# A change to a kernel

A Trainium2 kernel in Tile. Each change is traced through the code before it is run; then its result is given, and at the end why.

## The inputs

From the reference program:

~~~python
D_MODEL = 1024
BATCH = 1
SEQ = 1024
DEPTH = 2
DEC_BATCH = 1
DEC_SEQ = 32
PAST_LEN = 512
CHUNK = 64
Q_BLOCK = 128
N_MIXERS = 2
N_SSD = (DEPTH + 1) // 2
N_SB = DEPTH // 2
SSD_EXPAND = 2
D_INNER = SSD_EXPAND * D_MODEL
SSD_HEADDIM = 64
SSD_HEADS = D_INNER // SSD_HEADDIM
SSD_GROUPS = 8
SSD_HPG = SSD_HEADS // SSD_GROUPS
SSD_STATE = 128
SSD_CONV = 4
CONV_DIM = D_INNER + 2 * SSD_GROUPS * SSD_STATE
D_IN_PROJ = 2 * D_INNER + 2 * SSD_GROUPS * SSD_STATE + SSD_HEADS
SB_HEADS = 16
SB_HEADDIM = D_MODEL // SB_HEADS
SB_SCALE = 1.0 / math.sqrt(SB_HEADDIM)
D_FF = 4 * D_MODEL
EPS = 1e-6
kernel_name = 'hybrid_ssd_stickbreaking_stream_step'
_first_inputs = setup_inputs
_narrow_inputs = setup_inputs
~~~

The reference program's inputs, by name, type and shape:

~~~text
x_prompt: float32 [1, 1024, 1024]
x_sample: float32 [1, 32, 1024]
state_ssm: float32 [1, 1, 32, 64, 128]
state_conv: float32 [1, 1, 3, 4096]
cache_k: float32 [1, 1, 512, 16, 64]
cache_v: float32 [1, 1, 512, 16, 64]
norm_mix: float32 [2, 1024]
norm_mlp: float32 [2, 1024]
ssd_in_w: float32 [1, 1024, 6176]
ssd_conv_w: float32 [1, 4, 4096]
ssd_conv_b: float32 [1, 4096]
ssd_dt_bias: float32 [1, 32]
ssd_a_log: float32 [1, 32]
ssd_d: float32 [1, 32]
ssd_norm_w: float32 [1, 2048]
ssd_out_w: float32 [1, 2048, 1024]
sb_qkv_w: float32 [1, 1024, 3072]
sb_q_gain: float32 [1, 64]
sb_k_gain: float32 [1, 64]
sb_out_w: float32 [1, 1024, 1024]
mlp_up: float32 [2, 1024, 4096]
mlp_down: float32 [2, 4096, 1024]
~~~

## The kernel

This version passes the check below. Parts that the changes do not touch are left out, as marked.

~~~python
from contextlib import ExitStack
import concourse.bass as bass
import concourse.tile as tile
from concourse import mybir
from concourse._compat import with_exitstack
F32 = mybir.dt.float32
F32R = mybir.dt.float32r
BF16 = mybir.dt.bfloat16
AF = mybir.ActivationFunctionType
ALU = mybir.AluOpType
PSUM = bass.MemoryType.PSUM
D = 1024
SEQ = 1024
DEC = 32
T = SEQ + DEC
KD = D // 128
NG = 3
GW = T // NG
GRP = [slice(g * GW, (g + 1) * GW) for g in range(NG)]
EPS = 1e-6
PAST = 512
C_ONES = 0
C_BLK = 128
C_ID = 256
C_MASK = 384
C_NMIX = 512
C_NMLP = C_NMIX + 16
C_CW = C_NMLP + 16
C_CB = C_CW + 128
C_SC = C_CB + 32
C_DTB = C_SC + 96
C_AL = C_DTB + 1
C_DS = C_AL + 1
C_NW = C_DS + 16
C_QG = C_NW + 16
C_KG = C_QG + 1
C_HALF = C_KG + 1
NC_COLS = C_HALF + 4
def weave(main, side, lead=0):
    n, m = len(main), len(side)
    j = 0
    for i, f in enumerate(main):
        f()
        want = max(i + 1 - lead, 0) * m // (n - lead)
        while j < want:
            side[j]()
            j += 1
    while j < m:
        side[j]()
        j += 1
def late(make, n):
    box = []
    def go(i):
        if i == 0:
            box.extend(make())
            assert len(box) == n, len(box)
        box[i]()
    return [lambda i=i: go(i) for i in range(n)]
@with_exitstack
def hybrid_step(ctx: ExitStack, tc: tile.TileContext, xt, cst, cbf, w_in, w_out, w_up0, w_dn0, w_qkv, w_o,
                w_up1, w_dn1, ssm0, ck, cv, y_o, pssm_o, sssm_o, conv_o, pk_o, v_o):
    nc = tc.nc
    ve, sc, gp, te = nc.vector, nc.scalar, nc.gpsimd, nc.tensor
    dma = nc.sync.dma_start
    cp = ctx.enter_context(tc.tile_pool(name="cp", bufs=1))
    ap = ctx.enter_context(tc.tile_pool(name="ap", bufs=1))
    wp = ctx.enter_context(tc.tile_pool(name="wp", bufs=1))
    hx = ctx.enter_context(tc.tile_pool(name="hx", bufs=1))
    dp = ctx.enter_context(tc.tile_pool(name="dp", bufs=1, space=bass.MemoryType.DRAM))
    cs = cp.tile([128, NC_COLS], F32, name="cs", tag="cs")
    cb16 = cp.tile([128, 320], BF16, name="cb16", tag="cb16")
# ... lines 72 to 74 left out
    def col(c, n=1):
        return cs[:, c:c + n]
    rstd = ap.tile([128, T], F32, name="rstd", tag="rstd")
    xg = {}
    rota = {"ws": [0, 1], "wh": [0, 1, 2], "wl": [0, 1, 2]}
    def wtile(kind, dt, name):
        n = rota[kind].pop(0)
        rota[kind].append(n)
        return wp.tile([128, 1024], dt, name=f"{kind}_{name}", tag=f"{kind}{n}")
    def load_w(src, name):
        st = wtile("ws", F32, name)
        dma(st, src)
        return split_w(st, name)
    def split_w(st, name):
        hi = wtile("wh", F32R, name)
        lo = wtile("wl", F32R, name)
        sc.activation(hi, st, AF.Copy)
        ve.tensor_tensor(lo, st, hi.bitcast(F32), op=ALU.subtract)
        return hi, lo
    def gemm(src, xs, pp, evac, name, f0=0, w=None, tag="g", gmajor=False, mid=None, step=4):
        box = {}
        nk = len(xs)
        def start():
            box["w"] = w() if callable(w) else load_w(src, name)
            box["ps"] = [pp.tile([128, 512], F32, name=f"ps_{name}_{g}", tag=tag) for g in range(NG)]
# ... lines 100 to 114 left out
        def gstep(g, k0):
            if k0 == 0:
                if g == 0:
                    box["w"] = w() if callable(w) else load_w(src, name)
                box["ps"] = pp.tile([128, 512], F32, name=f"ps_{name}_{g}", tag=tag)
# ... lines 120 to 130 left out
        return [lambda k=k: kstep(k) for k in range(nk)]
    def run(thunks):
        for f in thunks:
            f()
    def xsplit(d, x, gain, name):
        h = ap.tile([128, T], F32R, name=f"xh_{name}", tag=f"xh{d}")
        l = ap.tile([128, T], F32R, name=f"xl_{name}", tag=f"xl{d}")
        if gain is None:
            sc.activation(h, x, AF.Copy)
            ve.tensor_tensor(l, x, h.bitcast(F32), op=ALU.subtract)
        else:
            sc.activation(h, x, AF.Copy, scale=gain)
            ve.scalar_tensor_tensor(l, x, gain, h.bitcast(F32), op0=ALU.mult, op1=ALU.subtract)
        xg[d] = (h, l)
    def newton(pss, n, out, m):
        for g, ps in enumerate(pss):
            ve.tensor_scalar(m[:, GRP[g]], ps[:, :GW], 1.0 / n, EPS, op0=ALU.mult, op1=ALU.add)
        rsqrt((m, out))
    def rsqrt(*pairs):
        for m, out in pairs:
            sc.activation(out, m, AF.Ln)
        for m, out in pairs:
            sc.activation(out, out, AF.Exp, scale=-0.5)
        for m, out in pairs:
            ve.scalar_tensor_tensor(m, m, -0.5, out, op0=ALU.mult, op1=ALU.mult)
            ve.tensor_tensor(m, m, out, op=ALU.mult)
            ve.scalar_tensor_tensor(out, m, 1.5, out, op0=ALU.add, op1=ALU.mult)
    def colsum(pp, tag, lhs, x, name):
        out = []
        for g in range(NG):
            ps = pp.tile([128, 512], F32, name=f"ss_{name}{g}", tag=tag)
            te.matmul(ps[:, :GW], lhs, x[:, GRP[g]], start=True, stop=True)
            out.append(ps)
        return out
    class Norm:
        def __init__(self, gain_col, tp, name, tag="sq", bufs=2):
            self.tp, self.name, self.gain, self.tag, self.bufs = tp, name, gain_col, tag, bufs
            self.n = 0
        def scratch(self, name):
            return self.tp.tile([128, T], F32, name=f"{name}_{self.name}", tag=self.tag, bufs=self.bufs)
        def add(self, d, x, sq=None, add=None):
            xsplit(d, x, col(self.gain + d), f"{self.name}{d}")
            if self.n == 0:
                self.acc = self.tp.tile([128, T], F32, name=f"acc_{self.name}", tag="acc", bufs=1)
            s = self.scratch(f"sq{d}") if self.n else self.acc
            if sq is gp:
                gp.tensor_tensor(s, x, x, op=ALU.mult)
            else:
                sc.activation(s, x, AF.Square)
            if self.n:
                (add or (ve if self.n == KD - 1 else gp)).tensor_tensor(self.acc, self.acc, s, op=ALU.add)
            self.n += 1
        def finish(self, pp, tag="g"):
            newton(colsum(pp, tag, ones, self.acc, self.name), D, rstd, self.acc)
    def ssd_layer():
        acs_d = dp.tile([32, T], F32, name="acs_d", tag="acs_d")
        een_d = dp.tile([32, 9], F32, name="een_d", tag="een_d")
        yn_d = dp.tile([16, 128, T], F32, name="yn_d", tag="yn_d")
        st = ExitStack()
        with st:
            sp = st.enter_context(tc.tile_pool(name="sp", bufs=1))
            qp = st.enter_context(tc.tile_pool(name="qp", bufs=2))
            first = ExitStack()
            pg = first.enter_context(tc.tile_pool(name="p0", bufs=6, space=PSUM))
            p1 = first.enter_context(tc.tile_pool(name="p1", bufs=2, space=PSUM))
            pa = None
            pre = [sp.tile([128, T + 6], F32, name=f"pre{i}", tag=f"pre{i}") for i in range(2)]
# ... lines 198 to 201 left out
            for d in range(KD):
                x = hx.tile([128, T], F32, name=f"x0_{d}", tag=f"h{d}")
# ... lines 204 to 208 left out
            SW = 288
            dtT = sp.tile([128, 9, 32], F32, name="dtT", tag="dtT")
            ddT = sp.tile([128, 9, 32], F32, name="ddT", tag="ddT")
            naT = sp.tile([128, 9, 32], F32, name="naT", tag="naT")
            een = sp.tile([128, 32, 9], F32, name="een", tag="een")
            def P32(n):
                return qp.tile([128, SW], F32, name=n, tag=n, bufs=1)
            v, dt, u, s, s2, q, acs, rs = (P32(n) for n in ("dtv", "dt", "dtu", "dts", "dts2", "dtq", "acs", "rs"))
            ve.memset(v[:, 256:SW], 0.0)
            def dt_evac(g, ps):
                t0, t1 = g * GW, (g + 1) * GW
                for sg in range(5):
                    lo, hi = max(256 * sg, t0), min(256 * sg + 256, t1, T)
                    if lo < hi:
                        p0, c0 = (32 * sg, lo - 256 * sg) if sg < 4 else (0, lo - 768)
                        ve.tensor_tensor(v[p0:p0 + 32, c0:c0 + hi - lo], ps[96:128, lo - t0:hi - t0],
                                         rstd[96:128, lo:hi], op=ALU.mult)
            def dt_chain():
                na = qp.tile([128, 1], F32, name="na", tag="na", bufs=1)
# ... lines 228 to 246 left out
                ee = qp.tile([128, 3], F32, name="ee", tag="ee", bufs=1)
# ... lines 248 to 262 left out
            def dt_tokens():
                for src, dst, scl, n in ((dt, dtT, 1.0, "dt"), (s, ddT, 1.0, "dd"), (acs, naT, -1.0, "na")):
                    ps = pg.tile([128, 512], F32, name=f"tp_{n}", tag="g")
                    for c in range(2):
                        te.transpose(ps[:, 128 * c:128 * c + 128], src[:, 128 * c:128 * c + 128], ident)
                    te.transpose(ps[0:32, 256:288], src[0:32, 256:SW], ident[0:32, 0:32])
                    sc.activation(dst[:, 0:8, :].rearrange("p (s c) h -> p c s h", c=2),
                                  ps[:, 0:256].rearrange("p (c s h) -> p c s h", c=2, h=32), AF.Copy, scale=scl)
                    sc.activation(dst[0:32, 8, :], ps[0:32, 256:288], AF.Copy, scale=scl)
            cwh = sp.tile([128, 160], F32, name="cwh", tag="cwh")
            sc.activation(cwh, cs[:, C_CW:C_CW + 160], AF.Copy, scale=0.5)
            cvo = sp.tile([128, 32, 6], F32, name="cvo", tag="cvo")
            slots = {}
            cnt = [0]
            def conv_tile(g, kind):
# ... lines 278 to 282 left out
                def evac(gi, ps):
                    lo, hi = gi * GW, (gi + 1) * GW
                    if hi <= SEQ:
                        ve.tensor_tensor(p[:, 3 + lo:3 + hi], ps, rstd[:, GRP[gi]], op=ALU.mult)
                    else:
                        n = SEQ - lo
                        ve.tensor_tensor(p[:, 3 + lo:3 + SEQ], ps[:, :n], rstd[:, lo:SEQ], op=ALU.mult)
                        ve.tensor_tensor(p[:, 6 + SEQ:], ps[:, n:], rstd[:, SEQ:], op=ALU.mult)
                        post()
                def post():
                    gp.tensor_copy(p[:, 3 + SEQ:6 + SEQ], cs[:, C_SC + 3 * ct:C_SC + 3 * ct + 3])
                    gp.tensor_copy(cvo[:, ct, 0:3], p[:, SEQ:SEQ + 3])
                    gp.tensor_copy(cvo[:, ct, 3:6], p[:, T + 3:T + 6])
                    n = SEQ + 3 + DEC
                    a = qp.tile([128, T + 6], F32, name=f"cv_{g}{kind}", tag="cv", bufs=2)
                    w = [cwh[:, 4 * ct + i:4 * ct + i + 1] for i in range(4)]
# ... lines 299 to 301 left out
                    o = hx.tile([128, T], F32, name=f"s_{g}{kind}", tag=f"h{4 * (g % 2) + slot}")
                    ve.scalar_tensor_tensor(o[:, :SEQ], p[:, 3:3 + SEQ], w[3], a[:, :SEQ], op0=ALU.mult, op1=ALU.add)
                    ve.scalar_tensor_tensor(o[:, SEQ:], p[:, 6 + SEQ:], w[3], a[:, SEQ + 3:n], op0=ALU.mult, op1=ALU.add)
                    sc.activation(a[:, :T], o, AF.Tanh)
                    ve.scalar_tensor_tensor(o, a[:, :T], 1.0, o, op0=ALU.add, op1=ALU.mult)
                    slots[g, kind] = o
                return gemm(w_in[fi], [xg[k] for k in range(KD)], pg, evac, f"i{fi}", gmajor=pa is not None)
            def z_tile(g, j):
                fi = 6 * g + 4 + j
                box = {}
                def slot():
                    if g == 7:
                        return hx.tile([128, T], F32, name=f"z_{g}{j}", tag=f"h{j}")
                    return qp.tile([128, T], F32, name=f"z_{g}{j}", tag=f"z{j}", bufs=1)
                def evac(gi, ps):
                    if gi == 0:
                        box["z"] = slot()
                    z = box["z"]
                    ve.scalar_tensor_tensor(z[:, GRP[gi]], ps, 0.5, rstd[:, GRP[gi]], op0=ALU.mult, op1=ALU.mult)
                    if gi == NG - 1:
                        t = qp.tile([128, T + 6], F32, name=f"zt_{g}{j}", tag="cv", bufs=2)
                        sc.activation(t[:, :T], z, AF.Tanh)
                        ve.scalar_tensor_tensor(z, t[:, :T], 1.0, z, op0=ALU.add, op1=ALU.mult)
                        slots[g, f"z{j}"] = z
                return gemm(w_in[fi], [xg[k] for k in range(KD)], pg, evac, f"i{fi}", gmajor=True)
            def scan_thunks(g):
                out = []
                box = {}
                def stage_a(c):
                    w = 128 if c < 8 else 32
                    tk = slice(128 * c, 128 * c + w)
                    B, C, x0, x1 = (slots[g, k] for k in ("B", "C", "x0", "x1"))
                    ab = qp.tile([128, 4, 128], F32, name=f"ab_{g}_{c}", tag="ab", bufs=3)
                    dma(ab[:, :, :w], acs_d[4 * g:4 * g + 4, tk].partition_broadcast(128))
                    A = pa.tile([128, 512], F32, name=f"pa_{g}_{c}", tag="pa", bufs=2)
                    te.matmul(A[0:w, 0:w], B[:, tk], C[:, tk], start=True, stop=True)
                    te.transpose(A[0:w, 128:256], x0[:, tk], ident)
                    te.transpose(A[0:w, 256:384], x1[:, tk], ident)
                    te.transpose(A[0:w, 384:512], B[:, tk], ident)
                    cbm = qp.tile([128, 128], F32, name=f"cbm_{g}_{c}", tag="cbm")
                    ve.tensor_tensor(cbm[0:w, :w], A[0:w, 0:w], cs[0:w, C_MASK:C_MASK + w], op=ALU.mult)
                    L = qp.tile([128, 4, 128], F32, name=f"L_{g}_{c}", tag="L")
# ... lines 344 to 348 left out
                    xd = qp.tile([128, 2, 256], F32, name=f"xd_{g}_{c}", tag="xd")
                    xv = A[0:w, 128:384].rearrange("p (h d) -> p h d", d=64)
                    for i, src in enumerate((dtT, ddT)):
                        ve.tensor_tensor(xd[0:w, i, :].rearrange("p (h d) -> p h d", d=64), xv,
                                         src[0:w, c, 4 * g:4 * g + 4, None].to_broadcast([w, 4, 64]), op=ALU.mult)
                    bt = qp.tile([128, 128], F32, name=f"bt_{g}_{c}", tag="bt")
                    sc.activation(bt[0:w, :], A[0:w, 384:512], AF.Copy)
                    if c > 0:
                        sc.activation(ab[:, :, :w], ab[:, :, :w], AF.Exp)
# ... lines 358 to 360 left out
                def stage_b(c):
                    w = 128 if c < 8 else 32
                    tk = slice(128 * c, 128 * c + w)
                    L, xd, bt, ce = box.pop(c)
                    if c == 8:
                        h = qp.tile([128, 256], F32, name=f"h0_{g}", tag="hst", bufs=3)
                        dma(h, ssm0[g])
                    elif c == 0:
                        h = None
                    else:
                        h = box["h"]
                    Bp = pa.tile([128, 512], F32, name=f"pb_{g}_{c}", tag="pb", bufs=2)
                    te.matmul(Bp[:, 256:512], bt[0:w, :], xd[0:w, 1, :], start=True, stop=True)
                    for hd in range(4):
                        o = Bp[64 * (hd % 2):64 * (hd % 2) + 64, 128 * (hd // 2):128 * (hd // 2) + w]
                        te.matmul(o, xd[0:w, 0, 64 * hd:64 * hd + 64], L[0:w, hd, :w], start=True, stop=(h is None))
                        if h is not None:
                            te.matmul(o, h[:, 64 * hd:64 * hd + 64], ce[:, hd, :w], start=False, stop=True)
                    hn = qp.tile([128, 256], F32, name=f"h_{g}_{c}", tag="hst", bufs=3)
                    if h is None:
                        ve.tensor_copy(hn, Bp[:, 256:512])
                    else:
                        ht = qp.tile([128, 256], F32, name=f"ht_{g}_{c}", tag="ht", bufs=1)
# ... lines 384 to 391 left out
                    if c == 7:
                        dma(pssm_o[g], hn)
                    if c == 8:
                        dma(sssm_o[g], hn)
                for c in range(9):
                    out.append(lambda c=c: stage_a(c))
                    if c > 0:
                        out.append(lambda c=c: stage_b(c - 1))
                out.append(lambda: stage_b(8))
                return out
            def gate(g):
                ys = [slots[g, f"x{j}"] for j in range(2)]
                box = {}
                def scratch(n):
                    return qp.tile([128, T + 6], F32, name=f"{n}_{g}", tag="cv", bufs=2)[:, :T]
                def a():
                    box["s"] = [scratch(f"gs{j}") for j in range(2)]
                    for j in range(2):
                        gp.tensor_tensor(ys[j], ys[j], slots[g, f"z{j}"], op=ALU.mult)
                        sc.activation(box["s"][j], ys[j], AF.Square)
                    gp.tensor_tensor(box["s"][0], box["s"][0], box["s"][1], op=ALU.add)
                def b():
                    newton(colsum(pa, "pb", ones, box["s"][0], f"g{g}"), 256, box["s"][1], box["s"][0])
                def c():
                    for j in range(2):
                        ve.scalar_tensor_tensor(ys[j], ys[j], col(C_NW + 2 * g + j), box["s"][1],
                                                op0=ALU.mult, op1=ALU.mult)
                        dma(yn_d[2 * g + j], ys[j])
                return [a, b, c]
            run(gemm(None, [xg[k] for k in range(KD)], pg, dt_evac, "dt", w=lambda: w48, mid=lambda: nm.finish(p1)))
            run(conv_tile(0, "B"))
            run(conv_tile(0, "C"))
            dt_chain()
            run(conv_tile(0, "x0"))
            run(conv_tile(0, "x1"))
            dt_tokens()
            first.close()
            pg = st.enter_context(tc.tile_pool(name="pg", bufs=4, space=PSUM, reuse_waits="tile"))
            pa = st.enter_context(tc.tile_pool(name="pa", bufs=2, space=PSUM, reuse_waits="tile"))
            for g in range(8):
# ... lines 432 to 441 left out
                weave(main, side, 4)
            dma(conv_o, cvo)
            gt = gate(7)
            gt[0]()
            X = load_x(xt, (2, 3, 4, 5, 0, 1, 6, 7))
            main = []
            for b in range(2):
                main += late(lambda b=b: down_block(w_out[b], load_o(yn_d, b, sp, lambda i: f"pre{i % 2}", 1), X, pg,
                                                    f"o{b}", gmajor=True), 24)
            run(main[:5] + gt[1:2] + main[5:10] + gt[2:] + main[10:])
        return yn_d, X
    def mlp_pools(st, stp, name):
        mp = st.enter_context(tc.tile_pool(name=f"mp{name}", bufs=2, reuse_waits="tile"))
        pp = stp.enter_context(tc.tile_pool(name=f"pp{name}", bufs=8, space=PSUM, reuse_waits="tile"))
        return mp, pp
    def accum(X, d, name, scaled=None, add=None):
        def f(g, ps):
            if scaled:
                v = scaled.tile([128, GW], F32, name=f"sx_{name}{d}{g}", tag="v", bufs=3)
                ve.tensor_tensor(v, ps, rstd[:, GRP[g]], op=ALU.mult)
                add.tensor_tensor(X[d][:, GRP[g]], X[d][:, GRP[g]], v, op=ALU.add)
            else:
                ve.tensor_tensor(X[d][:, GRP[g]], X[d][:, GRP[g]], ps, op=ALU.add)
        return f
    def down_block(src, xs, X, pp, name, done=None, gmajor=False, step=4, scaled=None, add=None, take=None):
        out = []
        box = {}
        def weights(dpair, j):
            if j == 0:
                box["w"] = take() if take else load_w(src[dpair], f"{name}_{dpair}")
            return box["w"]
        for dpair in range(4):
            for j in range(2):
                d = 2 * dpair + j
                out += gemm(None, xs, pp, accum(X, d, name, scaled, add), f"{name}_{d}", f0=128 * j,
                            w=lambda dpair=dpair, j=j: weights(dpair, j), gmajor=gmajor, step=step)
                if done:
                    out.append(lambda d=d: done(d))
        return out
    def mlp(X, nm, w_up, w_dn, mp, pp, name, done):
        mids = {}
        def up(f):
            def evac(g, ps):
                if g == 0:
                    mids[f] = (mp.tile([128, T], F32R, name=f"mh_{name}{f}", tag="mh", bufs=6),
                               mp.tile([128, T], F32R, name=f"ml_{name}{f}", tag="ml", bufs=6))
                h, l = mids[f]
                v = mp.tile([128, GW], F32, name=f"v_{name}{f}{g}", tag="v", bufs=3)
                sc.activation(v, ps, AF.Relu)
                sc.activation(h[:, GRP[g]], v, AF.Square)
                gp.tensor_tensor(v, v, v, op=ALU.mult)
                ve.tensor_tensor(l[:, GRP[g]], v, h[:, GRP[g]].bitcast(F32), op=ALU.subtract)
            run(gemm(w_up[f], [xg[k] for k in range(KD)], pp, evac, f"u{name}{f}"))
        for f in range(6):
            up(f)
            if f == 1:
                nm.finish(pp)
                sc.activation(rstd, rstd, AF.Square)
        for b in range(8):
            run(down_block(w_dn[b], [mids[4 * b + i] for i in range(4)], X, pp, f"d{name}{b}",
                           done if b == 7 else None, scaled=mp, add=gp if b < 7 else ve))
            for f in range(4 * b + 6, min(4 * b + 10, 32)):
                up(f)
    def attention(o_d, x_d, aa, pp, close_pp, k0):
        at = aa.enter_context(tc.tile_pool(name="at", bufs=1, reuse_waits="tile"))
        pools = {}
        xs = [xg[k] for k in range(KD)]
        data = {}
        extras = []
        done = [0]
# ... lines 512 to 516 left out
        def fetch():
            if todo:
                src, name = todo.pop(0)
                st = wtile("ws", F32, name)
                dma(st, src)
                staged.append((st, name))
        def split():
            if staged:
                ready.append(split_w(*staged.pop(0)))
                fetch()
        def later(n, *fs):
            extras.extend((done[0] + n, f) for f in fs)
            extras.sort(key=lambda e: e[0])
        def take(n=10):
            later(n, split)
            return ready.pop(0)
        h = [(hx, f"h{i}") for i in range(8)]
        w = [(wp, f"{kind}{i}") for kind, i in spare]
        places = h[:5] + w[:1] + h[5:] + w[1:] + [(at, "qx")]
        def operand(hp, n, name):
            pool, tag = places[n + 6 * (hp % 2)]
            return pool.tile([128, SEQ], F32R, name=name, tag=tag)
        def project(hp, j, first=False):
            box = {"r": k0}
            nm = f"{'kqv'[j]}{hp}"
            def stat_tile(shape, name):
                return (pools["w"].tile(shape, F32, name=name, tag="w") if pools else
                        pp.tile(shape, F32, name=name, tag="g"))
            def evac(g, ps):
                if j == 1:
                    q_evac(g, ps)
                else:
                    if g == 0:
                        box["r"] = at.tile([128, T], F32, name=f"raw_{nm}", tag="raw", bufs=2)
                    ve.tensor_tensor(box["r"][:, GRP[g]], ps, rstd[:, GRP[g]], op=ALU.mult)
                if g == NG - 1:
                    parts = (kparts, qparts, vparts)[j]()
                    if first:
                        data[hp, j, "parts"] = [f for _, f in parts]
                    else:
                        for n, f in parts:
                            later(n, f)
            def q_evac(g, ps):
                if g == 0:
                    box["sq"] = at.tile([128, T], F32, name=f"sq_{nm}", tag="sqq", bufs=1)
                    data[hp, j] = [tuple(operand(hp, n + hd, f"q_{nm}{hd}{n}") for n in (2, 4)) for hd in range(2)]
                    qs = at.tile([128, 2 * DEC], F32, name=f"qs_{hp}", tag="qs", bufs=2)
                    gp.memset(qs, 0.0)
                    data[hp, "qs"] = qs
                sc.activation(box["sq"][:, GRP[g]], ps, AF.Square)
                n = min(GW, SEQ - g * GW)
                t = slice(g * GW, g * GW + n)
                for hd, (h, l) in enumerate(data[hp, j]):
                    a, b = (slice(64 * i, 64 * i + 64) for i in (hd, 1 - hd))
                    sc.activation(h[a, t], ps[a, :n], AF.Copy)
                    ve.tensor_tensor(l[a, t], ps[a, :n], h[a, t].bitcast(F32), op=ALU.subtract)
                    if g == NG - 1:
                        ve.tensor_scalar(data[hp, "qs"][a, DEC * hd:DEC * hd + DEC], ps[a, n:], col(C_QG)[a], None,
                                         op0=ALU.mult)
                        dma(h[b].bitcast(F32), h[a].bitcast(F32))
                        dma(l[b].bitcast(F32), l[a].bitcast(F32))
            def vparts():
                r = box["r"]
                V = at.tile([128, 9, 128], F32, name=f"V_{hp}", tag="V", bufs=2)
                data[hp, "V"] = V
                def tr(c0, n):
                    ps = stat_tile([128, 4, 128], f"vt_{hp}{c0}")
                    w = 32 if c0 == 8 else 128
                    for c in range(c0, c0 + n):
                        te.transpose(ps[0:w, c - c0, :], r[:, 128 * c:128 * c + w], ident)
                    sc.activation(V[0:w, c0:c0 + n, :], ps[0:w, :n, :], AF.Copy)
                    if c0 == 8:
                        data[hp, "ready"] = True
                return [(0, lambda: dma(v_o[hp], r)), (2, lambda: tr(0, 4)), (3, lambda: tr(4, 4)), (4, lambda: tr(8, 1))]
            def qparts():
                m, t = (at.tile([128, 17], F32, name=f"{n}_{nm}", tag=n, bufs=2) for n in ("qm", "qt"))
                sn = at.tile([128, 2, 17], F32, name=f"qn_{nm}", tag="qn", bufs=2)
                gp.memset(m, 1.0)
                def stat():
                    ps = stat_tile([128, 512], f"ss_{nm}")
                    for c in range(8):
                        te.matmul(ps[:, 2 * c:2 * c + 2], box["sq"][:, 128 * c:128 * c + 128], blk[:, 0:128:64],
                                  start=True, stop=True)
                    for hd in range(2):
                        te.matmul(ps[32 * hd:32 * hd + 32, 16:17], box["sq"][:, SEQ:], blk[:, 64 * hd:64 * hd + 1],
                                  start=True, stop=True)
                    for r, c in ((128, slice(0, 16)), (64, slice(16, 17))):
                        ve.scalar_tensor_tensor(m[0:r, c], ps[0:r, c], 1.0 / 64, em[0:r, c], op0=ALU.mult, op1=ALU.add)
                def norm():
                    rsqrt((m, t), data[hp, 0, "rms"])
                    for i, f in enumerate((-0.125, 0.125)):
                        ve.tensor_scalar(sn[:, i, :], t, f, None, op0=ALU.mult)
                    data[hp, "scale"] = sn
                return [(2, stat), (3, norm)] + [(11 + i, f) for i, f in enumerate(data[hp, 0, "rest"])]
            def kparts():
                r = box["r"]
                m = at.tile([128, T], F32, name=f"sq_{nm}", tag="sq", bufs=1)
                rs = at.tile([128, T], F32, name=f"rs_{nm}", tag="rs", bufs=1)
                def stat(g):
                    ps = stat_tile([128, 512], f"ss_{nm}{g}")
                    te.matmul(ps[:, :GW], blk, m[:, GRP[g]], start=True, stop=True)
                    ve.tensor_scalar(m[:, GRP[g]], ps[:, :GW], 1.0 / 64, EPS, op0=ALU.mult, op1=ALU.add)
                def rest(hd):
                    if hd == 0:
                        ve.scalar_tensor_tensor(r, r, col(C_KG), rs, op0=ALU.mult, op1=ALU.mult)
                        dma(pk_o[hp], r)
                        ks = at.tile([128, DEC], F32, name=f"ks_{hp}", tag="ks", bufs=2)
                        ve.tensor_copy(ks, r[:, SEQ:])
                        data[hp, "ks"] = ks
                        data[hp, 0] = []
                    a, b = (slice(64 * i, 64 * i + 64) for i in (hd, 1 - hd))
                    h = operand(hp, hd, f"k_{nm}{hd}")
                    sc.activation(h[a], r[a, :SEQ], AF.Copy, scale=col(C_QG)[a])
                    ve.scalar_tensor_tensor(h[b], r[a, :SEQ], col(C_QG)[a], h[a].bitcast(F32),
                                            op0=ALU.mult, op1=ALU.subtract)
                    data[hp, 0].append(h)
                data[hp, 0, "rms"] = (m, rs)
                data[hp, 0, "rest"] = [lambda: rest(0), lambda: rest(1)]
                return [(1, lambda: sc.activation(m, r, AF.Square))] + [(3 + g, lambda g=g: stat(g)) for g in range(NG)]
            if hp == j == 0:
                return [f for _, f in kparts()]
            return gemm(None, xs, pp if first else pools["g"], evac, nm, w=(lambda: ready.pop(0)) if first else take,
                        gmajor=not first, step=1)
        def stick(z, W, np_, nm, sn):
            p = at.tile([128, SEQ], F32, name=f"p_{nm}", tag="p", bufs=2)
            b = at.tile([128, SEQ], F32, name=f"b_{nm}", tag="b", bufs=3)
            for t, f in ((p, 0), (b, 1)):
                c = 0
                for ps, w in z:
                    sc.activation(t[0:np_, c:c + w], ps[0:np_, :w], AF.Sigmoid, scale=sn[0:np_, f])
                    c += w
            ve.tensor_tensor_scan(p[0:np_, 1:W][:, ::-1], p[0:np_, 1:W][:, ::-1], p[0:np_, 1:W][:, ::-1], 1.0,
                                  op0=ALU.mult, op1=ALU.bypass)
            gp.tensor_tensor(b[0:np_, 0:W - 1], b[0:np_, 0:W - 1], p[0:np_, 1:W], op=ALU.mult)
            return b
        class Unit:
            def __init__(self, hp, i, h):
                self.hp, self.i, self.h = hp, i, h
                self.cost = 0.375 * (i + 1) + 0.1
                self.pieces = [(c0, min(4, i + 1 - c0)) for c0 in range(0, i + 1, 4)]
                self.ps, self.wt = {}, {}
            def scores(self):
                hp, i, h = self.hp, self.i, self.h
                k, (qh, ql) = data[hp, 0][h], data[hp, 1][h]
                W = 128 * (i + 1)
                nz = 1 if W <= 512 else 2
                n = W // nz
                qb = slice(128 * i, 128 * i + 128)
                zs = []
                for pc in range(nz):
                    z = pools["z"].tile([128, 512], F32, name=f"z_{hp}{i}{h}{pc}", tag="z")
                    nn = max(n, 256)
                    kc = slice(pc * n, pc * n + nn)
                    te.matmul(z[:, :nn], qh[:, qb], k[:, kc], start=True, stop=False)
                    te.matmul(z[:, :nn], ql[:, qb], k[:, kc], start=False, stop=(pc < nz - 1))
                    if pc == nz - 1:
                        te.matmul(z[:, n - 128:n], cb16[:, 0:128], cb16[:, 128:256], start=False, stop=True)
                    zs.append((z, n))
                self.b = stick(zs, W, 128, f"{hp}{i}{h}", data[hp, "scale"][:, :, 2 * i + h:2 * i + h + 1])
            def transposes(self, c0, n):
                nm = f"{self.hp}{self.i}{self.h}{c0}"
                ps = pools["w"].tile([128, 4, 128], F32, name=f"wt_{nm}", tag="w")
                for c in range(n):
                    te.transpose(ps[:, c, :], self.b[:, 128 * (c0 + c):128 * (c0 + c) + 128], ident)
                wt = at.tile([128, 4, 128], F32, name=f"wts_{nm}", tag="wt", bufs=4)
                if c0 == 0:
                    sc.activation(wt[:, :n, :], ps[:, :n, :], AF.Copy)
                else:
                    ve.tensor_copy(wt[:, :n, :], ps[:, :n, :])
                self.wt[c0] = wt
            def products(self, c0, n):
                hp, i, h = self.hp, self.i, self.h
                V = data[hp, "V"]
                if h == 0 and c0 == 0:
                    data[hp, "o"] = pools["o"].tile([128, 512], F32, name=f"o_{hp}{i}", tag="o")
                o = data[hp, "o"]
                for c in range(n):
                    te.matmul(o[64 * h:64 * h + 64, :128], V[:, c0 + c, 64 * h:64 * h + 64], self.wt[c0][:, c, :],
                              start=(c0 + c == 0), stop=(c0 + c == i))
                if h == 1 and c0 + n == i + 1:
                    O = at.tile([128, 128], F32, name=f"O_{hp}{i}", tag="O", bufs=2)
                    sc.activation(O, o[:, :128], AF.Copy)
                    dma(o_d[hp, :, 128 * i:128 * i + 128], O)
        class Sample:
            cost = 4.0
            pieces = [(0, 5)]
            def __init__(self, hp):
                self.hp = hp
            def scores(self):
                hp = self.hp
                k = at.tile([128, PAST], F32, name=f"ck_{hp}", tag="ck", bufs=1)
                dma(k, ck[hp])
                self.cv = at.tile([128, 4, 128], F32, name=f"cv_{hp}", tag="cvs", bufs=1)
                dma(self.cv, cv[hp])
                z0 = pools["z"].tile([128, 512], F32, name=f"zs_{hp}", tag="z")
                z1 = pools["z"].tile([128, 512], F32, name=f"zt_{hp}", tag="z")
                qs = data[hp, "qs"]
                te.matmul(z0[0:64, :PAST], qs, k, start=True, stop=True)
                te.matmul(z1[0:64, :DEC], qs, data[hp, "ks"], start=True, stop=False)
                te.matmul(z1[0:64, :DEC], cb16[:, 0:64], cb16[:, 256:288], start=False, stop=True)
                self.b = stick([(z0, PAST), (z1, DEC)], PAST + DEC, 64, f"s{hp}",
                               data[hp, "scale"][:, :, 16:17])
            def transposes(self, c0, n):
                hp = self.hp
                ps = pools["w"].tile([128, 8, 64], F32, name=f"wt_s{hp}", tag="w")
                for c in range(5):
                    w = 128 if c < 4 else DEC
                    te.transpose(ps[0:w, c, :], self.b[0:64, 128 * c:128 * c + w], ident[0:64, 0:64])
                self.wt = at.tile([128, 5, 64], F32, name=f"wts_s{hp}", tag="wt", bufs=4)
                sc.activation(self.wt[:, 0:4, :], ps[:, 0:4, :], AF.Copy)
                sc.activation(self.wt[0:DEC, 4, :], ps[0:DEC, 4, :], AF.Copy)
            def products(self, c0, n):
                hp, wt = self.hp, self.wt
                o = pools["o"].tile([128, 512], F32, name=f"o_s{hp}", tag="o")
                for c in range(4):
                    te.matmul(o[:, :64], self.cv[:, c, :], wt[:, c, :], start=(c == 0), stop=False)
                te.matmul(o[:, :64], data[hp, "V"][0:DEC, 8, :], wt[0:DEC, 4, :], start=False, stop=True)
                O = at.tile([128, DEC], F32, name=f"Os_{hp}", tag="Os", bufs=2)
                for h in range(2):
                    r = slice(64 * h, 64 * h + 64)
                    sc.activation(O[r], o[r, DEC * h:DEC * h + DEC], AF.Copy)
                dma(o_d[hp, :, SEQ:], O)
        fetch()
        split()
        with tc.manual_schedule(engines={mybir.EngineType.PE, mybir.EngineType.Activation}):
            kp = project(0, 0, True)
            run(project(0, 1, True))
            kp[0]()
            split()
            ps = pp.tile([128, 512], F32, name="ps_em", tag="g")
            for c in range(8):
                te.matmul(ps[:, 2 * c:2 * c + 2], rstd[0:1, 128 * c:128 * c + 128], ones[0:1, 0:2], start=True, stop=True)
            for hd in range(2):
                te.matmul(ps[32 * hd:32 * hd + 32, 16:17], rstd[0:1, SEQ:], ones[0:1, 0:1], start=True, stop=True)
            em = at.tile([128, 17], F32, name="em", tag="em")
            gp.memset(em, 1.0)
            for r, c in ((128, slice(0, 16)), (64, slice(16, 17))):
                sc.activation(em[0:r, c], ps[0:r, c], AF.Square, scale=EPS ** -0.5)
            ve.reciprocal(em, em)
            gv = project(0, 2, True)
            qp = data[0, 1, "parts"]
            run(gv[:1] + kp[1:] + qp[:2] + [split] + gv[1:])
            run(qp[2:])
            run(project(1, 0, True) + [split])
            close_pp()
            for n, b in (("g", 2), ("z", 3), ("w", 2), ("o", 1)):
                pools[n] = aa.enter_context(tc.tile_pool(name=f"at{n}", bufs=b, space=PSUM, reuse_waits="tile"))
        for n, f in enumerate(data[1, 0, "parts"]):
            later(3 + n, f)
        units = []
        for hp in range(8):
            units += [Sample(hp)] + [Unit(hp, i, h) for i in range(8) for h in range(2)]
        per = len(units) // 8
        STEP = 0.447
        X = []
        steps = []
        for hp in range(1, 8):
            for h, j in ((hp, 1), (hp, 2), (hp + 1, 0)):
                if h < 8:
                    steps += late(lambda h=h, j=j: project(h, j), NG * KD)
        def fill(n):
            for _ in range(n):
                if extras and extras[0][0] <= done[0]:
                    extras.pop(0)[1]()
                if steps:
                    steps.pop(0)()
                    done[0] += 1
        prev = None
        def out(u):
            while (u.hp, "ready") not in data:
                extras.pop(0)[1]()
            for pc in u.pieces:
                u.products(*pc)
        with tc.manual_schedule(engines={mybir.EngineType.PE, mybir.EngineType.Activation}):
            units[0].scores()
            units[1].scores()
            first = data[0, 2, "parts"]
            run(first[:3])
            later(2, first[3])
            for hp in range(8):
                mine = units[per * hp:per * hp + per]
                if hp < 7:
                    share = round(len(steps) / (7 - hp))
                else:
                    X += load_x(x_d, range(8))
                    steps += down_block(None, load_o(o_d, 0, at, "raw", 2), X, pools["g"], "p0", gmajor=True, step=1,
                                        take=lambda: take(20))
                    share = 60
                given, spent = 0, 0.0
                total = sum(u.cost for u in mine) + STEP * share
                for n, u in enumerate(mine):
                    if per * hp + n + 2 < len(units):
                        units[per * hp + n + 2].scores()
                    spent += u.cost
                    want = round((total * (n + 1) / per - spent) / STEP)
                    k = max(0, min(want, share) - given)
                    if n == per - 1:
                        k = share - given
                    given += k
                    fill(k // 2)
                    for pc in u.pieces:
                        u.transposes(*pc)
                    fill(k - k // 2)
                    if prev:
                        out(prev)
                    prev = u
            fill(4)
            out(prev)
            while steps or extras:
                fill(1)
        for kind, n in spare:
            rota[kind].append(n)
        return X
    def load_x(src, order):
        X = [hx.tile([128, T], F32, name=f"X_{src.tensor.name}{d}", tag=f"h{order[d]}") for d in range(KD)]
        for d in range(KD):
            dma(X[d], src[d])
        return X
    def load_o(src, b, tp, tag, bufs=2, mids=False):
        xs = []
        for i in range(4):
            y = tp.tile([128, T], F32, name=f"yl_{tp.name}{b}{i}", tag=tag(i) if callable(tag) else tag, bufs=bufs)
            dma(y, src[4 * b + i])
            if mids:
                xs.append((tp.tile([128, T], F32R, name=f"yh_{tp.name}{b}{i}", tag="mh", bufs=6),
                           tp.tile([128, T], F32R, name=f"yo_{tp.name}{b}{i}", tag="ml", bufs=6)))
                sc.activation(xs[i][0], y, AF.Copy)
                ve.tensor_tensor(xs[i][1], y, xs[i][0].bitcast(F32), op=ALU.subtract)
            else:
                xsplit(4 * (b % 2) + i, y, None, f"y{b}{i}")
                xs.append(xg[4 * (b % 2) + i])
        return xs
    yn_d, X = ssd_layer()
    x_d = dp.tile([KD, 128, T], F32, name="x_d", tag="x_d")
    o_d = dp.tile([KD, 128, T], F32, name="o_d", tag="o_d")
    stp = ExitStack()
    with ExitStack() as st:
        mp, pp = mlp_pools(st, stp, "a")
        nm = Norm(C_NMLP, mp, "n1")
        nm2 = Norm(C_NMIX + 8, mp, "n2")
        for b in range(2, 4):
            run(down_block(w_out[b], load_o(yn_d, b, mp, "sq", mids=b == 3), X, pp, f"o{b}",
                           (lambda d: nm.add(d, X[d])) if b == 3 else None))
        def done(d):
            dma(x_d[d], X[d])
            nm2.add(d, X[d])
        mlp(X, nm, w_up0, w_dn0, mp, pp, "a", done)
        k0 = hx.tile([128, T], F32, name="raw_k0", tag="h6")
        run(gemm(w_qkv[0], [xg[k] for k in range(KD)], pp,
                 lambda g, ps: ve.tensor_tensor(k0[:, GRP[g]], ps, rstd[:, GRP[g]], op=ALU.mult), "k0",
                 mid=lambda: nm2.finish(pp)))
    with ExitStack() as st:
        X = attention(o_d, x_d, st, pp, stp.close, k0)
    with ExitStack() as st:
        mp, pp = mlp_pools(st, st, "b")
        nm = Norm(C_NMLP + 8, mp, "n3")
        run(down_block(w_o[1], load_o(o_d, 1, mp, "sq", mids=True), X, pp, "p1", lambda d: nm.add(d, X[d])))
        mlp(X, nm, w_up1, w_dn1, mp, pp, "b", lambda d: dma(y_o[d], X[d]))
def _layout(i):
    import ml_dtypes
    import numpy as np
    def tiles(w, kt, fw):
        k, f = w.shape
        a = w.reshape(k // (128 * kt), kt, 128, f // fw, fw).transpose(0, 3, 2, 1, 4)
        return np.ascontiguousarray(a.reshape(k // (128 * kt), f // fw, 128, kt * fw))
    def cols(v):
        return v.reshape(-1, 128).T
# ... lines 884 to 897 left out
    c[:, C_DTB] = np.tile(i["ssd_dt_bias"][0], 4)
    c[:, C_AL] = np.tile(i["ssd_a_log"][0], 4)
    c[:, C_DS:C_DS + 16] = cols(np.repeat(i["ssd_d"][0], 64))
    c[:, C_NW:C_NW + 16] = cols(i["ssd_norm_w"])
    c[:, C_QG] = np.tile(i["sb_q_gain"][0], 2)
    c[:, C_KG] = np.tile(i["sb_k_gain"][0], 2)
# ... lines 904 to 927 left out
_INS = ["xt", "cst", "cbf", "w_in", "w_out", "w_up0", "w_dn0", "w_qkv", "w_o", "w_up1", "w_dn1", "ssm0", "ck", "cv"]
_OUTS = {"y": (KD, 128, T), "pssm": (8, 128, 256), "sssm": (8, 128, 256), "conv": (128, 32, 6),
         "pk": (8, 128, T), "v": (8, 128, T)}
def kernel(**inputs):
# ... lines 932 to 937 left out
    for n in _INS:
        arrays[f"in_{n}"] = lay[n]
        args.append(nc.dram_tensor(f"in_{n}", lay[n].shape, mybir.dt.from_np(lay[n].dtype), kind="ExternalInput").ap())
    for n, s in _OUTS.items():
        args.append(nc.dram_tensor(f"out_{n}", s, F32, kind="ExternalOutput").ap())
# ... lines 943 to 946 left out
def _unlay(o):
    import numpy as np
    c = np.ascontiguousarray
    def tokens(a):
        return a.reshape(D, T).T
    y, k, v = tokens(o["y"]), tokens(o["pk"]), tokens(o["v"])
    conv = o["conv"].transpose(2, 1, 0).reshape(6, 4096)
    ps, ss = (c(o[n].transpose(0, 2, 1)).reshape(1, 1, 32, 64, 128) for n in ("pssm", "sssm"))
    heads = (1, 1, -1, 16, 64)
    return (c(y[None, :SEQ]), c(y[None, SEQ:]), ps, c(conv[None, None, 0:3]),
            c(k[:SEQ]).reshape(heads), c(v[:SEQ]).reshape(heads), ss, c(conv[None, None, 3:6]),
            c(k[SEQ:]).reshape(heads), c(v[SEQ:]).reshape(heads))
~~~

## The check

Each version is built for the chip and then run in the instruction-level simulator with its race detector on. The run must end, and the outputs must be finite and agree with the reference within bounds. A version can fail by a data race, a semaphore race, a deadlock, NaN or inf, wrong values, a read of memory that it has not written, or a refusal by the build. The simulator fills memory that was never written with NaN and refuses most reads of bytes that still belong to an earlier tile. Tile gives a tile its slot at its first write; tiles of one tag take their slots in the order in which the code first writes them, while other ready work may be reordered; a deadlock over slots is found when the kernel is built.

## Change 1, to the kernel above

~~~diff
--- before.py
+++ after.py
@@ -558,7 +558,7 @@
                             later(n, f)
             def q_evac(g, ps):
                 if g == 0:
-                    box["sq"] = at.tile([128, T], F32, name=f"sq_{nm}", tag="sqq", bufs=1)
+                    box["sq"] = at.tile([128, T], F32, name=f"sq_{nm}", tag="rs", bufs=1)
                     data[hp, j] = [tuple(operand(hp, n + hd, f"q_{nm}{hd}{n}") for n in (2, 4)) for hd in range(2)]
                     qs = at.tile([128, 2 * DEC], F32, name=f"qs_{hp}", tag="qs", bufs=2)
                     gp.memset(qs, 0.0)
@@ -566,9 +566,11 @@
                 sc.activation(box["sq"][:, GRP[g]], ps, AF.Square)
                 n = min(GW, SEQ - g * GW)
                 t = slice(g * GW, g * GW + n)
+                halves = [(slice(64 * i, 64 * i + 64), slice(64 - 64 * i, 128 - 64 * i)) for i in range(2)]
+                for (h, _), (a, _) in zip(data[hp, j], halves):
+                    sc.activation(h[a, t], ps[a, :n], AF.Copy)
                 for hd, (h, l) in enumerate(data[hp, j]):
-                    a, b = (slice(64 * i, 64 * i + 64) for i in (hd, 1 - hd))
-                    sc.activation(h[a, t], ps[a, :n], AF.Copy)
+                    a, b = halves[hd]
                     ve.tensor_tensor(l[a, t], ps[a, :n], h[a, t].bitcast(F32), op=ALU.subtract)
                     if g == NG - 1:
                         ve.tensor_scalar(data[hp, "qs"][a, DEC * hd:DEC * hd + DEC], ps[a, n:], col(C_QG)[a], None,
@@ -607,7 +609,7 @@
                     for i, f in enumerate((-0.125, 0.125)):
                         ve.tensor_scalar(sn[:, i, :], t, f, None, op0=ALU.mult)
                     data[hp, "scale"] = sn
-                return [(2, stat), (3, norm)] + [(11 + i, f) for i, f in enumerate(data[hp, 0, "rest"])]
+                return [(2, stat), (3, norm)] + [(16 + i, f) for i, f in enumerate(data[hp, 0, "rest"])]
             def kparts():
                 r = box["r"]
                 m = at.tile([128, T], F32, name=f"sq_{nm}", tag="sq", bufs=1)
@@ -639,7 +641,7 @@
                         gmajor=not first, step=1)
         def stick(z, W, np_, nm, sn):
             p = at.tile([128, SEQ], F32, name=f"p_{nm}", tag="p", bufs=2)
-            b = at.tile([128, SEQ], F32, name=f"b_{nm}", tag="b", bufs=3)
+            b = at.tile([128, SEQ], F32, name=f"b_{nm}", tag="b", bufs=4)
             for t, f in ((p, 0), (b, 1)):
                 c = 0
                 for ps, w in z:
@@ -767,7 +769,7 @@
         for hp in range(8):
             units += [Sample(hp)] + [Unit(hp, i, h) for i in range(8) for h in range(2)]
         per = len(units) // 8
-        STEP = 0.447
+        STEP, AHEAD = 0.447, 3
         X = []
         steps = []
         for hp in range(1, 8):
@@ -781,32 +783,40 @@
                 if steps:
                     steps.pop(0)()
                     done[0] += 1
-        prev = None
+        prev, ys = None, []
+        def load_y(i):
+            y = at.tile([128, T], F32, name=f"y_{i}", tag=("sq", "rs", "raw", "raw")[i], bufs=(1, 1, 2, 2)[i])
+            dma(y, o_d[i])
+            return y
         def out(u):
             while (u.hp, "ready") not in data:
                 extras.pop(0)[1]()
             for pc in u.pieces:
                 u.products(*pc)
         with tc.manual_schedule(engines={mybir.EngineType.PE, mybir.EngineType.Activation}):
-            units[0].scores()
-            units[1].scores()
             first = data[0, 2, "parts"]
-            run(first[:3])
-            later(2, first[3])
+            for n in range(AHEAD):
+                units[n].scores()
+                first[n]()
+            later(2, *first[AHEAD:])
             for hp in range(8):
                 mine = units[per * hp:per * hp + per]
                 if hp < 7:
                     share = round(len(steps) / (7 - hp))
                 else:
                     X += load_x(x_d, range(8))
-                    steps += down_block(None, load_o(o_d, 0, at, "raw", 2), X, pools["g"], "p0", gmajor=True, step=1,
+                    for i in range(4):
+                        xsplit(i, ys[i], None, f"y{i}")
+                    steps += down_block(None, [xg[i] for i in range(4)], X, pools["g"], "p0", gmajor=True, step=1,
                                         take=lambda: take(20))
                     share = 60
+                if hp == 6:
+                    later(share - 20, lambda: ys.extend(load_y(i) for i in range(4)))
                 given, spent = 0, 0.0
                 total = sum(u.cost for u in mine) + STEP * share
                 for n, u in enumerate(mine):
-                    if per * hp + n + 2 < len(units):
-                        units[per * hp + n + 2].scores()
+                    if per * hp + n + AHEAD < len(units):
+                        units[per * hp + n + AHEAD].scores()
                     spent += u.cost
                     want = round((total * (n + 1) / per - spent) / STEP)
                     k = max(0, min(want, share) - given)
~~~

### Trace

1. The diff, hunk by hunk.
 - `q_evac`: `box["sq"]` moves from tag "sqq" to tag "rs" (bufs=1), shared with `rs_{nm}` of `kparts`.
 - `q_evac`: both Act copies into `h[a, t]` are issued before the two Vector subtracts, through a `halves` list.
 - `qparts`: the two `rest` pieces move from +11, +12 to +16, +17 steps.
 - `stick`: tag "b" goes from 3 to 4 slots.
 - `AHEAD = 3` replaces the literal 2; three `scores()` calls start the loop, interleaved with `first[0..2]`.
 - `load_y` is new: tiles on tags "sq", "rs", "raw", "raw", filled by DMA from `o_d[0..3]`, queued in hp 6 by `later(share - 20, ...)`. At hp 7 `xsplit` reads them; `load_o(o_d, 0, at, "raw", 2)` is gone.

2. `halves`: i=0 gives (0:64, 64:128), i=1 gives (64:128, 0:64). These equal the old `a, b`. Each subtract still follows the copy of its own half, and the DMAs into `h[b]` follow both. Values unchanged.

3. Tag "rs". The write order is sq_q(hp), rs_k(hp), sq_q(hp+1). sq_q's last read is `stat` at +2; rs_k is first written by `norm` at +3, through `rsqrt`. rs_k's last read is `rest(0)` at +16. The next q projection starts 48 steps after this one ends, so its first evac comes long after. For hp 0, `qp[:2]` then `qp[2:]` run before any later q. The chain holds.

4. Space. Tag "sqq" (T×4 = 4224 bytes) disappears and "b" gains one slot of 4096 bytes, so the pool shrinks by 128 bytes per partition.

5. Step counts. `steps` holds 7·48 + 6·24 = 480 thunks. Shares: 480/7→69, 411/6=68.5→68, 343/5→69, 274/4=68.5→68, 206/3→69, 137/2=68.5→68, then 69. `done[0]` at the start of hp 6 is therefore 411. The block of hp starts at 72(hp−1): q7 is steps 432–455, v7 is 456–479, k7 is 408–431, v6 is 384–407.

6. Do `ks` and the k operands exist before the third unit ahead needs them? Sample(7) is scored at hp 6, n=14. Through n=13 `spent` is 23.675 and total is 63.443, so want = round((52.247−23.675)/0.447) = 64 and `done[0]` is 475. `rest` was queued while `done[0]` was 455, due at 471 and 472. Both have been popped. For hp 5 the due steps are 399 and 400 against 406. Closed. The first loop takes `first[0..2]` and leaves `first[3]`, four parts in all; also closed. Units 0 to 2 together with the ones held for `out` need no more than four "b" tiles: at n the live ones are n−1 through n+3 at most, and n's own is read by `transposes` before the next `scores`; the reads of n−1's "b" were done in the earlier trip. Four fit.

7. `load_y`: when does it run? It is due at 411 + 49 = 460. Entries due earlier (stat 457, norm 458, the k7 statistics 432–436, a split at 442) have all been popped, one per step, so it runs at `done[0]` = 460.
 - y_0 on "sq": the earlier holder is m of k7, whose last use is `norm` at 458. Clear.
 - y_1 on "rs": rs_k7 is still read by `rest(0)` at 471, so this DMA has to wait for work coded later. Vector work may still go ahead, so this alone does not close a cycle.
 - The data: `o_d[0..3]` were stored units ago.

8. Tag "raw", two slots. First writes in code order around here: v6 (evac of group 0, about step 391), k7 (about 415), y_2 and y_3 (both at 460), then v7. With `step=1` and gmajor, v7's group 0 occupies steps 456–463, so `box["r"]` for v7 cannot be written before the eighth step, 463. The body of `gstep` is left out, but an evac cannot precede its group's last matmul. So v7's raw tile comes after y_2 and y_3.
 - y_2 takes v6's slot; v6 was last read by `tr(8, 1)` at 411 and by its `v_o` store. Free.
 - y_3 takes k7's slot, read by `rest` at 471 and 472 and by `dma(pk_o[hp], r)`.
 - v7 needs the slot of y_2 or y_3 back.

9. When are y_2 and y_3 released? Their only readers are in `xsplit(i, ys[i], None, ...)`: `sc.activation(h, x, AF.Copy)` and a Vector subtract, coded at the top of hp 7, after every instruction of hp 6. The block is under `tc.manual_schedule(engines={PE, Activation})`, which keeps these two engines in code order. Can Act reach `xsplit(2)` while v7's evac is held?

10. Follow PE. v7's groups draw PSUM from `pools["g"]`, opened with 2 slots. Group 0 (456–463) and group 1 (464–471) take both. Group 2 starts at step 472 and needs group 0's slot, which is released only after `ve.tensor_tensor(box["r"][:, GRP[g]], ps, ...)` has read it. That instruction waits for the raw slot. PE therefore stops at step 472's matmul.

11. Follow Act. After step 472 the code reaches `done[0]` = 475 at the end of n=13; at n=14 Sample(7)'s `scores` puts matmuls on PE behind the stopped one, and `stick` puts Sigmoid activations on Act reading those PSUM tiles. They precede `xsplit` in Act's order. So the cycle is: v7 evac waits for y_2's release; that waits for Act's `xsplit(2)`; that stands behind Sigmoids of Sample(7); these wait for PE; PE waits for v7's evac. Could Vector reordering help? It cannot: the blocked evac is the only Vector work that breaks the chain, and "raw" is granted in code order.

12. Could v7's raw take a slot ahead of y_3, which itself waits for k7? Tiles of a tag get their first writes in code order, so no. The older code loaded these tiles at hp 7, after v7's raw had been written, so v7's tile stood first in the tag and this cycle did not arise.

13. Weighing: steps 2, 3, 4 and 6 close. Steps 8–11 give a slot cycle independent of timing, since it rests on code order on PE and Act and on slot order in "raw". y_1's and y_3's waits add nothing earlier that is certain. The forecast is a slot deadlock around v7's first evac in hp 6, which should be found when the kernel is built.

Verdict before the run: it deadlocks (chance of passing: 4 in 100).

### Result

The version deadlocked.

~~~text
DeadlockException: Deadlock detected!
Tile X_x_d_86373_22191 (needed by I-22199, InstDMACopy from kernel.py::843) is waiting for a slot of tag 'h3' of pool 'hx' (bufs=1); all of that tag's slots are held by q_q612_20763.
Tile X_x_d_86371_22189 (needed by I-22197, InstDMACopy from kernel.py::843) is waiting for a slot of tag 'h1' of pool 'hx' (bufs=1); all of that tag's slots are held by k_k61_21135.
Tile X_x_d_86377_22195 (needed by I-22203, InstDMACopy from kernel.py::843) is waiting for a slot of tag 'h7' of pool 'hx' (bufs=1); all of that tag's slots are held by q_q702_21605.
Tile ws_p1_1_23185 (needed by I-23186, InstDMACopy from kernel.py::86) is waiting for a slot of tag 'ws1' of pool 'wp' (bufs=1); all of that tag's slots are held by q_q704_21606.
Tile ps_v7_2_22012 (needed by I-22013, InstMatmult from kernel.py::125) is waiting for a slot of tag 'g' of pool 'atg' (bufs=2); all of that tag's slots are held by ps_v7_0_21778, ps_v7_1_21902.
Tile raw_v7_21889 (needed by I-21890, InstTensorTensor from kernel.py::551) is waiting for a slot of tag 'raw' of pool 'at' (bufs=2); all of that tag's slots are held by y_2_21840, y_3_21842.
Tile X_x_d_86375_22193 (needed by I-22201, InstDMACopy from kernel.py::843) is waiting for a slot of tag 'h5' of pool 'hx' (bufs=1); all of that tag's slots are held by k_k70_22002.
Tile X_x_d_86376_22194 (needed by I-22202, InstDMACopy from kernel.py::843) is waiting for a slot of tag 'h6' of pool 'hx' (bufs=1); all of that tag's slots are held by k_k71_22009.
Tile ws_p2_22409 (needed by I-22410, InstDMACopy from kernel.py::521) is waiting for a slot of tag 'ws0' of pool 'wp' (bufs=1); all of that tag's slots are held by ws_p1_21934.
If the tiles on a line above must be live at the same time, raise bufs= for their tag or give some of them another tag.
  line 953, in kernel: with tile.TileContext(nc) as tc:
~~~

## Trying a fix

Steps 8 to 11 found this fault: raw_v7_21889 waits for tag 'raw', held by y_2_21840 and y_3_21842, and ps_v7_2_22012 waits behind ps_v7_0_21778. The first writes of y_2 and y_3 must follow v7's raw tile; y_0 and y_1 may stay.

~~~diff
--- before.py
+++ after.py
@@ -812,5 +812,6 @@
                     share = 60
                 if hp == 6:
-                    later(share - 20, lambda: ys.extend(load_y(i) for i in range(4)))
+                    later(share - 20, lambda: ys.extend(load_y(i) for i in range(2)))
+                    later(share - 6, lambda: ys.extend(load_y(i) for i in range(2, 4)))
                 given, spent = 0, 0.0
                 total = sum(u.cost for u in mine) + STEP * share
~~~

The second pair is due at 411 + 63 = 474, after v7's first evac, likely at 463, and k7's last `rest` at 472. v7 takes v6's slot and y_2 takes k7's. y_3 can reuse y_2's slot after `xsplit(2)`, so it need not wait for v7's later transposes. The remaining risk is a fault hidden in the three-unit lead or the shared "rs" tag; their recounted orders close. Chance of passing: 85 in 100.

The patched version passed the check.

The pass confirms that putting `y_2` and `y_3` after v7's raw tile cures the deadlock for the check; it was not run on a chip. The early load of `y_0` and `y_1` at 460 stays. The try's "must" is too strong: the message also names more slots or another tag. Part of the prefetch is given up: `y_2` waits until 474, and `y_3` still needs the slot of `y_2` or v7, so it cannot load before `xsplit(2)`. The first evac at 463 rests on left-out lines of `gstep`, as "likely" says.

## Why change 1 failed

The rule: tiles of one tag are first written in code order, and a slot comes back only after its tile's last reader. A prefetch therefore must not hold every slot that a later tile of the tag could use when the prefetch's own last reader waits, by data or by engine order, for that later tile.

Before the change, `load_o` at the top of hp 7 wrote its tiles after v7's raw tile and beside the `xsplit` calls that read them.

On a chip. The build stops while the instructions are being ordered, so no program exists and nothing reaches a chip.

On a chip. The build stops while the instructions are being ordered, so no program exists and nothing reaches a chip.

The trace in hindsight. The forecast was right, and steps 8 to 11 decided it. Step 6 is false in "the live ones are n−1 through n+3 at most": that range is five tiles, while n through n+3, four, are live, since n−1's "b" was read a trip earlier. Steps 8 and 10 place the evac and PSUM use though `gstep` is partly left out; the ids in the message agree with that order. Step 11 follows Sample(7); an earlier link is Unit(6,7,1), scored at n=13 just after step 472. A shorter link also closes the loop: `xsplit(2)` rewrites tag "xh2", which v7's group 2 matmuls still read.

To carry over. When a prefetch borrows slots of a rotating tag, list that tag's first writes in code order and check, for each tile that must wait for the prefetch's slot, that the prefetch's reader does not wait for that tile in turn, above all where the reader sits on an engine kept in code order. A later tile of the tag is no fault by itself: in the patch `y_3` is coded between `y_2` and `xsplit(2)`, which does not wait for it.
